# A change to a kernel

A Trainium2 kernel in Tile. Each change is traced through the code before it is run; then its result is given, and at the end why.

## The inputs

From the reference program:

~~~python
D_MODEL = 2048
BATCH = 1
SEQ = 256
DEPTH = 1
CHUNK = 64
Q_BLOCK = 128
SB_HEAD_DIM = 128
SB_WIDTH = D_MODEL // 4
SB_HEADS = SB_WIDTH // SB_HEAD_DIM
FOX_HEAD_DIM = 128
FOX_WIDTH = D_MODEL // 4
FOX_HEADS = FOX_WIDTH // FOX_HEAD_DIM
RWKV_HEAD_DIM = 64
RWKV_WIDTH = D_MODEL // 2
RWKV_HEADS = RWKV_WIDTH // RWKV_HEAD_DIM
DECAY_LORA = 64
AAA_LORA = 64
GATE_LORA = 160
RWKV_IN = 3 * RWKV_WIDTH + DECAY_LORA + AAA_LORA + GATE_LORA
N_BRANCHES = 3
N_IN = 3 * SB_WIDTH + 3 * FOX_WIDTH + FOX_HEADS + RWKV_IN + N_BRANCHES * D_MODEL
D_FF = 4 * D_MODEL
RMS_EPS = 1e-6
RWKV_GN_EPS = 64e-5
kernel_name = 'hybrid_sb_fox_rwkv7_block'
_drawn_inputs = setup_inputs
def setup_inputs(seed: int = 0) -> dict:
    key = jax.random.key(seed)
    ks = jax.random.split(key, 24)
    L, D = DEPTH, D_MODEL
    def nrm(k, shape, scale):
        return jax.random.normal(k, shape, jnp.float32) * scale
    return {
        'x': nrm(ks[0], (BATCH, SEQ, D), 1.0),
        'norm_mix_pre': 1.0 + nrm(ks[1], (L, D), 0.05),
        'norm_mix_post': 1.0 + nrm(ks[2], (L, D), 0.05),
        'norm_mlp_pre': 1.0 + nrm(ks[3], (L, D), 0.05),
        'norm_mlp_post': 1.0 + nrm(ks[4], (L, D), 0.05),
        'w_in': nrm(ks[5], (L, D, N_IN), D ** -0.5),
        'b_forget': 1.0 + nrm(ks[6], (L, FOX_HEADS), 0.5),
        'rwkv_mu': jax.random.uniform(ks[7], (L, RWKV_IN), jnp.float32),
        'rwkv_w0': nrm(ks[8], (L, RWKV_WIDTH), 0.5),
        'rwkv_w_up': nrm(ks[9], (L, DECAY_LORA, RWKV_WIDTH), 0.5 * DECAY_LORA ** -0.5),
        'rwkv_a0': nrm(ks[10], (L, RWKV_WIDTH), 0.1),
        'rwkv_a_up': nrm(ks[11], (L, AAA_LORA, RWKV_WIDTH), 0.5 * AAA_LORA ** -0.5),
        'rwkv_g_up': nrm(ks[12], (L, GATE_LORA, RWKV_WIDTH), GATE_LORA ** -0.5),
        'rwkv_k_k': 0.85 + nrm(ks[13], (L, RWKV_WIDTH), 0.05),
        'rwkv_k_a': 1.0 + nrm(ks[14], (L, RWKV_WIDTH), 0.05),
        'rwkv_r_k': nrm(ks[15], (L, RWKV_HEADS, RWKV_HEAD_DIM), 0.1),
        'rwkv_ln_w': 1.0 + nrm(ks[16], (L, RWKV_WIDTH), 0.05),
        'rwkv_ln_b': nrm(ks[17], (L, RWKV_WIDTH), 0.01),
        'w_branch_a': nrm(ks[18], (L, SB_WIDTH, D), SB_WIDTH ** -0.5),
        'w_branch_b': nrm(ks[19], (L, FOX_WIDTH, D), FOX_WIDTH ** -0.5),
        'w_branch_c': nrm(ks[20], (L, RWKV_WIDTH, D), RWKV_WIDTH ** -0.5),
        'w_out': nrm(ks[21], (L, D, D), D ** -0.5),
        'w_mlp_up': nrm(ks[22], (L, D, D_FF), D ** -0.5),
        'w_mlp_down': nrm(ks[23], (L, D_FF, D), D_FF ** -0.5),
    }
def setup_inputs(seed=0):
    import zlib
    import numpy as np
    out = dict(_drawn_inputs(seed))
    spreads = {}
    factors = {'rwkv_k_k': 52.361, 'rwkv_ln_w': 2.799, 'rwkv_ln_b': 25.048}
    for name, (base, spread) in spreads.items():
        noise = np.random.default_rng([zlib.crc32(name.encode()), seed]).standard_normal(out[name].shape)
        drawn = base * np.exp(spread * noise) if base else spread * noise
        out[name] = __import__('jax').numpy.asarray(drawn.astype(out[name].dtype))
    for name, factor in factors.items():
        out[name] = (out[name] * factor).astype(out[name].dtype)
    return out
~~~

## The kernel

This version passes the check below. Parts that the changes do not touch are left out, as marked.

~~~python
import itertools
import math
from contextlib import ExitStack
import numpy as np
import concourse.bass as bass
import concourse.tile as tile
from concourse import mybir
from concourse._compat import with_exitstack
F32 = mybir.dt.float32
F32R = mybir.dt.float32r
AF = mybir.ActivationFunctionType
ALU = mybir.AluOpType
AX = mybir.AxisListType
PSUM = bass.MemoryType.PSUM
T = 256
D = 2048
KT = 16
# ... lines 18 to 35 left out
for _n, _w in (("ident", 128), ("ones", 128), ("bones", 128), ("trig", 128), ("cen", 128),
# ... lines 37 to 42 left out
def hybrid_block(ctx, tc, xt, x, gains, params, consts, lora, gup, wst, out):
    nc = tc.nc
    V, A, G, PE = nc.vector, nc.scalar, nc.gpsimd, nc.tensor
# ... lines 46 to 52 left out
    def nm(s):
        uid[0] += 1
        return f"{s}_{uid[0]}"
    def gps():
        return pg.tile([128, 512], F32, tag="gps", name=nm("gps"), bufs=4)
    def mps():
        return pm.tile([128, 512], F32, tag="mps", name=nm("mps"), bufs=4)
# ... lines 60 to 73 left out
    def CR(name):
        c0 = CC[name][0] - 128
        return cr[:, c0:c0 + 128]
    def twice(o, w, hi, lo):
        PE.matmul(o, w, hi, start=True, stop=False)
        PE.matmul(o, w, lo, start=False, stop=True)
    def P(name, i=0, r=slice(0, 128)):
        return par[r, PC[name] + i:PC[name] + i + 1]
    done = {}
# ... lines 83 to 88 left out
    def step():
        if mix[0] is None or fin[0] or (wait[0] is not None and wait[0] not in done):
# ... lines 91 to 97 left out
        if isinstance(r, tuple):
# ... lines 99 to 102 left out
            if r[0] == "stage":
                hold[0] = r[2] if len(r) > 2 else 2.0
            return r[0] != "stage"
# ... lines 106 to 131 left out
    def wsplit(raw, n=None, now=True):
# ... lines 133 to 135 left out
        wq.append((hi, lo))
        low = lambda: V.tensor_tensor(lo, raw, hi.bitcast(F32), ALU.subtract)
# ... lines 138 to 145 left out
    def gemm(ps, hi, lo, pks, first, last, tick=lambda: None):
# ... lines 147 to 157 left out
        ps = gps()
# ... lines 159 to 162 left out
    def tok(pks, lag=1, mid=(), cols=((0, 512),), pre=None):
        ps = [gps(), gps()]
# ... lines 165 to 173 left out
        for k0 in range(0, n, 2):
# ... lines 175 to 177 left out
            if k0 >= n - 2 * lag:
                prod(hl, k0, 0)
                kept.append((hl, k0))
# ... lines 181 to 193 left out
        for a, b in cols:
            for i, (hl, k0) in enumerate(kept):
# ... lines 196 to 205 left out
    def split(src, dst, scale=None):
        if scale is None:
            A.activation(dst[:, 0:T], src, AF.Copy)
            V.tensor_tensor(dst[:, T:], src, dst[:, 0:T].bitcast(F32), ALU.subtract)
        else:
            ins = A.activation(dst[:, 0:T], src, AF.Copy, scale=scale)
            V.scalar_tensor_tensor(dst[:, T:], src, scale, dst[:, 0:T].bitcast(F32), ALU.mult, ALU.subtract)
# ... lines 213 to 216 left out
        A.activation(y, t, AF.Exp, scale=-0.5)
# ... lines 218 to 224 left out
    rp = p1.enter_context(tc.tile_pool(name="rp", bufs=1))
# ... lines 226 to 228 left out
        return rp.tile([128, T], F32, tag="g1", name=nm("g1"), bufs=21)
    z = tmp()
    G.memset(z, 0.0)
# ... lines 232 to 235 left out
    G.memset(dum, 0.0)
# ... lines 237 to 263 left out
    for i, v in enumerate((CE, GN_EPS, -0.5, 0.5)):
        G.memset(cst[:, i:i + 1], v)
# ... lines 266 to 270 left out
    ps = mps()
# ... lines 272 to 275 left out
    def xsplit(k):
        if k < 6:
            u = rp.tile([128, 512], F32R, tag="BK", name=nm("xpk"), bufs=8)
        elif k < 11:
            u = rp.tile([128, 512], F32R, tag="AX", name=nm("xpk"), bufs=5)
# ... lines 281 to 283 left out
        xpk.append(u)
# ... lines 285 to 307 left out
    def part(u, q, lo):
        hi, raw = w[u, q][0], rawq[u, q]
        if lo:
            V.tensor_tensor(w[u, q][1], raw, hi.bitcast(F32), ALU.subtract)
# ... lines 312 to 376 left out
    side.append(lambda: const(ones, consts[:, 128:128 + NR]))
    side.append(rounded)
    side.append(lambda: const(con, consts[:, 128 + NR:]))
    wpos[0] = 8
    def norm():
        ps = mps()
# ... lines 383 to 395 left out
    def column():
        ps = mps()
# ... lines 398 to 410 left out
    for h, n in enumerate((0, 0, 0, 0, 1, 3, 4, 3)):
        ps = qb[h] if h < 4 else unit(xpk)
        qk.append(g1())
# ... lines 414 to 425 left out
    def few():
        wz.append(rp.tile([128, KT, 64], F32, tag="m", name="wz", bufs=4))
# ... lines 428 to 432 left out
    side.append(few)
    done["sbq"], done["sbk"] = qk[:4], qk[4:]
    def sb_mix():
        yield ("need", "sb")
        q, k, v = done["sbq"], done["sbk"], done["sbv"]
# ... lines 438 to 441 left out
        for h in range(4):
            ps = mps()
# ... lines 444 to 446 left out
            yield ("stage", 0.1, 0.0) if h == 1 else 0.1
        for hp in range(2):
            hs = slice(2 * hp, 2 * hp + 2)
            V.tensor_scalar(m0[:, hs], z[:, hs], 0.0, None, ALU.min)
            V.scalar_tensor_tensor(t[:, hs], m0[:, hs], 2.0, z[:, hs], ALU.mult, ALU.subtract)
            A.activation(t[:, hs], t[:, hs], AF.Exp)
            yield 2.0
        A.activation(t, t, AF.Ln, bias=1.0)
        for hp in range(2):
            hs = slice(2 * hp, 2 * hp + 2)
            V.tensor_tensor(t[:, hs], m0[:, hs], t[:, hs], ALU.subtract)
            V.tensor_tensor(z[:, hs], t[:, hs], z[:, hs], ALU.subtract)
            for h in (2 * hp, 2 * hp + 1):
                for c in (0, 256):
                    G.tensor_tensor(z[:, h, c:c + 128], z[:, h, c:c + 128], C("mst"), ALU.mult)
            yield ("stage", 1.8, 2 + 6 * hp)
        for hp in range(2):
            hs = slice(2 * hp, 2 * hp + 2)
            for l in (zh, zl):
                l.append(rp.tile([128, 2, 384], F32R, tag="m", name=nm("zs"), bufs=4))
            A.activation(zh[hp], z[:, hs], AF.Copy)
            V.tensor_tensor(zl[hp], z[:, hs], zh[hp].bitcast(F32), ALU.subtract)
            yield ("stage", 0.9, 2)
        for hp in range(2):
            ps = mps()
            o = ps.rearrange("p (a b) -> p a b", a=2)
            PE.matmul(o, CR("trig"), zh[hp][:, :, 0:256], start=True, stop=False)
            PE.matmul(o, CR("trig"), zl[hp][:, :, 0:256], start=False, stop=False)
            PE.matmul(o[:, :, 128:256], CR("ones"), zh[hp][:, :, 256:384], start=False, stop=False)
            PE.matmul(o[:, :, 128:256], CR("ones"), zl[hp][:, :, 256:384], start=False, stop=True)
# ... lines 477 to 479 left out
        ps = mps()
        for hp in range(2):
            twice(ps[:, 256 * hp:256 * hp + 256].rearrange("p (a b) -> p a b", a=2), CR("trig"),
# ... lines 483 to 485 left out
        for hp in range(2):
            hs = slice(2 * hp, 2 * hp + 2)
            A.activation(m0[:, hs], m0[:, hs], AF.Exp)
            for h in (2 * hp, 2 * hp + 1):
                for c in (0, 256):
                    G.tensor_tensor(m0[:, h, c:c + 128], m0[:, h, c:c + 128], C("mst"), ALU.mult)
            yield ("stage", 0.2, 1 + 8 * hp)
        out = []
        for h in range(4):
            ps = mps()
# ... lines 496 to 499 left out
            out.append(y)
            yield 0.35
        done["ya"] = out
    def fox_mix():
        yield ("need", "fox")
        q, k, v, f = done["foxq"], done["foxk"], done["foxv"], done["zz"]
# ... lines 506 to 514 left out
        V.scalar_tensor_tensor(lf, m0, 2.0, lf, ALU.mult, ALU.subtract)
        A.activation(lf, lf, AF.Exp)
        A.activation(lf, lf, AF.Ln, bias=1.0)
        V.tensor_tensor(m0, m0, lf, ALU.subtract)
        G.memset(one, 1.0)
# ... lines 520 to 524 left out
        V.tensor_tensor(ls[R, 1, :], lf, ls[R, 0, :].bitcast(F32), ALU.subtract)
        yield ("stage", 3.0, 4)
        ps = mps()
# ... lines 528 to 533 left out
        for hp in range(2):
            ps = mps()
# ... lines 536 to 540 left out
        for h in range(4):
            ps = mps()
            PE.matmul(ps[:, 0:128], q[h][:, 0:128], k[h][:, 0:128], start=True, stop=True)
            PE.matmul(ps[:, 128:384], q[h][:, 128:256], k[h], start=True, stop=True)
            V.scalar_tensor_tensor(w[:, h, 0:128], ps[:, 0:128], ATT_SCALE, cb[:, h, 0:128], ALU.mult, ALU.subtract)
            V.scalar_tensor_tensor(w[:, h, 128:384], ps[:, 128:384], ATT_SCALE, cb[:, h, :], ALU.mult, ALU.subtract)
# ... lines 547 to 551 left out
        V.tensor_reduce(mx[:, 0:4], w[:, :, 0:128], AX.X, ALU.max)
        V.tensor_reduce(mx[:, 4:8], w[:, :, 128:384], AX.X, ALU.max)
# ... lines 554 to 559 left out
        yield ("stage", 0.1)
        V.reciprocal(ri, su)
        for h in range(4):
            V.tensor_scalar(w[:, h, 0:128], w[:, h, 0:128], ri[:, h:h + 1], None, ALU.mult)
            V.tensor_scalar(w[:, h, 128:384], w[:, h, 128:384], ri[:, 4 + h:5 + h], None, ALU.mult)
            yield ("stage" if h == 3 else "go", 0.4, 3)
        for hp in range(2):
            for h in (2 * hp, 2 * hp + 1):
                ps = mps()
# ... lines 569 to 571 left out
            yield ("stage", 0.2)
        out = []
        for hp in range(2):
            for h in (2 * hp, 2 * hp + 1):
                ps = mps()
# ... lines 577 to 580 left out
                out.append(y)
            yield ("stage", 0.8)
        done["yb"] = out
    def narrow():
        ps = gps()
# ... lines 586 to 589 left out
    def shift(ps, i, dst, n=128):
        b, t = tmp(), tmp()
        zp = rp.tile([128, T + 1], F32, tag="zp", name=nm("zp"), bufs=2)
        G.memset(zp[:, 0:1], 0.0)
# ... lines 594 to 603 left out
    def rwkv_lora():
        yield ("need", "lora")
        xl, sy, zz = done["zx"], done["zy"], done["zz"]
# ... lines 607 to 614 left out
        for t, src in ((xs, xl), (ss, sy)):
            A.activation(t[:, 0, :], src, AF.Copy)
            V.tensor_tensor(t[:, 1, :], src, t[:, 0, :].bitcast(F32), ALU.subtract)
        st = rp.tile([96, T], F32R, name="st")
        A.activation(st, zz[0:96], AF.Copy)
        V.tensor_tensor(st[64:96], zz[64:96], st[64:96].bitcast(F32), ALU.subtract)
        done["xl"], done["sy"], done["sz"] = xs, ss, st
        yield 2.4
    def pair(tag="AX", bufs=5):
        return rp.tile([128, 2, T], F32R, tag=tag, name=nm("hl"), bufs=bufs)
    def heads(ps, hi, lo):
        twice(ps, CR("bones"), *(t.rearrange("p a b -> p (a b)") for t in (hi, lo)))
    def rwkv_half(hf):
        PR = range(4 * hf, 4 * hf + 4)
        xl, sy, sz = done["xl"], done["sy"], done["sz"]
# ... lines 630 to 637 left out
        for i2 in range(2):
            hi, lo = pair(), pair()
            for i, p in enumerate(PR[2 * i2:2 * i2 + 2]):
                yield ("need", f"k{p}")
                kx[p] = done[f"k{p}"]
                s = tmp()
                A.activation(s, kx[p], AF.Square, scale=P("kk", p))
                A.activation(hi[:, i, :], s, AF.Copy)
                V.tensor_tensor(lo[:, i, :], s, hi[:, i, :].bitcast(F32), ALU.subtract)
            hls.append((hi, lo))
            yield 0.8
        A.activation(lor[0], lraw, AF.Copy)
        V.tensor_tensor(lor[1], lraw, lor[0].bitcast(F32), ALU.subtract)
        yield ("stage", 0.8, 3)
        pss = []
        for hi, lo in hls:
            pss.append(mps())
            heads(pss[-1], hi, lo)
        sc, sqs = B6[:, 4:6, :], []
        for i2, ps in enumerate(pss):
            sq = rp.tile([128, 2, T], F32, tag="AX", name=nm("sq"), bufs=5)
            V.tensor_scalar(sq, ps.rearrange("p (a b) -> p a b", a=2), 1e-24, None, ALU.max)
            A.activation(B6[:, 2 * i2:2 * i2 + 2, :], sq, AF.Ln, scale=float(2.0 ** 20))
            sqs.append(sq)
        yield ("stage", 1.0, 1)
        A.activation(B6[:, 0:2, :], B6[:, 0:2, :], AF.Exp, scale=-0.5)
        A.activation(B6[:, 2:4, :], B6[:, 2:4, :], AF.Exp, scale=-0.5)
        yield ("stage", 0.1, 1)
        for i2, sq in enumerate(sqs):
            ri = B6[:, 2 * i2:2 * i2 + 2, :]
            V.tensor_scalar(ri, ri, 1024.0, None, ALU.mult)
            V.tensor_tensor(sc, ri, ri, ALU.mult)
            yield 1.2
            V.tensor_tensor(sc, sc, sq, ALU.mult)
            V.tensor_scalar(sc, sc, -0.5, 1.5, ALU.mult, ALU.add)
            V.tensor_tensor(ri, ri, sc, ALU.mult)
            yield 1.9
        SC = rp.tile([128, 32, 128], F32, tag="SC", name=nm("SC"), bufs=1)
        At, Bt, Kt, Xt, bon = {}, {}, {}, {}, {}
        ecol = rp.tile([128, 4, 4], F32, tag="ecol", name=nm("ecol"), bufs=2)
        kps, low = {}, []
        def gates(i, p):
            if i % 2 == 0:
                low[:] = mps(), mps()
                for u in range(2):
                    c = 128 * (i + u)
                    for n, (a, b) in enumerate(((0, 0), (0, 1), (1, 0))):
                        for o, r in zip(low, (slice(0, 64), slice(64, 128))):
                            PE.matmul(o[:, T * u:T * u + T], lor[a][r, c:c + 128], xl[r, b, :], start=n == 0,
                                      stop=n == 2)
            ps, ps2 = (o[:, T * (i % 2):T * (i % 2) + T] for o in low)
            lw = rp.tile([128, T], F32, tag="lw", name=nm("lw"), bufs=1)
            c = rp.tile([128, T], F32, tag="cs", name=nm("cs"), bufs=1)
            th = rp.tile([128, T], F32, tag="tha", name=nm("tha"), bufs=1)
            em = rp.tile([128, T], F32, tag="em", name=nm("em"), bufs=1)
            ep = rp.tile([128, 4, 65], F32, tag="ep", name=nm("ep"), bufs=1)
            A.activation(lw, ps, AF.Tanh, scale=0.5, bias=wah[:, p:p + 1])
            A.activation(th, ps2, AF.Tanh, scale=0.5, bias=wah[:, 8 + p:9 + p])
            A.activation(lw, lw, AF.Identity, scale=CE, bias=cst[:, 0:1])
            V.tensor_tensor_scan(c, C("scan"), lw, 0.0, ALU.mult, ALU.add)
            yield ("stage", 0.7, 0.7)
            c4 = c.rearrange("p (c t) -> p c t", c=4)
            G.memset(ep[:, :, 0:1], 1.0)
            A.activation(ep[:, :, 1:65], c4, AF.Exp)
            A.activation(em, c, AF.Exp, scale=-1.0)
            G.tensor_copy(ecol[:, i, :], ep[:, :, 64])
            kp = g1()
            A.activation(kp, th, AF.Identity, scale=wah[:, 16 + p:17 + p], bias=oka[:, p:p + 1])
            V.tensor_tensor(kp, kp, kx[p], ALU.mult)
            kn[p] = rp.tile([128, T], F32, tag="kkr", name=nm("kkr"), bufs=1)
            V.scalar_tensor_tensor(kn[p], kx[p], P("kk", p), rin[i], ALU.mult, ALU.mult)
            V.scalar_tensor_tensor(th, th, 1.0, em, ALU.add, ALU.mult)
            At[p] = rp.tile([128, 4, 128], F32, tag="AX", name=nm("At"), bufs=5)
            Bt[p] = rp.tile([128, 4, 128], F32, tag="BK", name=nm("Bt"), bufs=8)
            kn4 = kn[p].rearrange("p (c t) -> p c t", c=4)
            G.tensor_tensor(Bt[p][:, :, 0:64], kn4, ep[:, :, 0:64], ALU.mult)
            V.scalar_tensor_tensor(At[p][:, :, 0:64], kn4, -0.5, th.rearrange("p (c t) -> p c t", c=4),
                                   ALU.mult, ALU.mult)
            V.tensor_tensor(At[p][:, :, 64:128], kp.rearrange("p (c t) -> p c t", c=4),
                            em.rearrange("p (c t) -> p c t", c=4), ALU.mult)
            yield 2.8
            yield ("need", f"r{p}")
            r = done[f"r{p}"]
            G.tensor_tensor(Bt[p][:, :, 64:128], r.rearrange("p (c t) -> p c t", c=4), ep[:, :, 1:65], ALU.mult)
            V.scalar_tensor_tensor(kp, r, P("rk", p), kp, ALU.mult, ALU.mult)
            t = kps[p] = pair("BK", 8)
# ... lines 724 to 734 stand in the diff
                for h in range(2):
                    hr = slice(64 * h, 64 * h + 64)
                    PE.matmul(pss[h][:, cc * 128:cc * 128 + 128], At[p][hr, cc, :], Bt[p][hr, cc, :],
                              start=True, stop=True)
            psk = mps()
            for cc in range(4):
# ... lines 741 to 746 stand in the diff
                                C("scm").unsqueeze(1).to_broadcast([128, 4, 128]), ALU.mult)
            Kt[p] = rp.tile([128, 4, 128], F32, tag="BK", name=nm("Kt"), bufs=8)
# ... lines 749 to 776 stand in the diff
        tp = rp.tile([64, T], F32, tag="kkr", name=nm("tp"), bufs=1)
        Tf = Ti.rearrange("p a b -> p (a b)")
        G.memset(Tf, 0.0)
        G.memset(Tf[:, 0:1024:33], 1.0)
        for b in range(2):
            br = slice(32 * b, 32 * b + 32)
            for c in (slice(0, 16), slice(16, 32)):
                V.transpose(out=U[br, c], in_=SC[br, :, 32 * b:32 * b + 32][:, :, c].rearrange("s l t -> s t l"))
                yield 1.0
        for s in range(31):
            n, m = 31 - s, s + 1
            t3 = tp[:, 0:n * m].rearrange("p (a b) -> p a b", a=n)
            V.tensor_tensor(t3, U[:, s + 1:32, s:s + 1].to_broadcast([64, n, m]),
                            Ti[:, s:s + 1, 0:m].to_broadcast([64, n, m]), ALU.mult)
            V.tensor_tensor(Ti[:, s + 1:32, 0:m], Ti[:, s + 1:32, 0:m], t3, ALU.add)
            yield 0.25 + n * m * 2.1e-3
        TW = rp.tile([64, 32, 32], F32, tag="b6", name=nm("TW"), bufs=1)
        for c in (slice(0, 16), slice(16, 32)):
            V.transpose(out=TW[0:32, :, c].rearrange("t l i -> t i l"), in_=Ti[0:32, :, c].rearrange("l t i -> l i t"))
            yield 1.0
        for b in range(2):
            br = slice(32 * b, 32 * b + 32)
            for c in (slice(0, 16), slice(16, 32)):
                V.transpose(out=SC[br, :, 32 * b:32 * b + 32][:, :, c].rearrange("i l t -> i t l"), in_=Ti[br, c])
                yield ("stage", 1.0, 0.5 + 3 * b * (c.start > 0))
        ps = mps()
        for j in range(32):
            PE.matmul(ps[32 * (j % 4):32 * (j % 4) + 32, j // 4 * 32:j // 4 * 32 + 32], SC[0:32, j, 32:64],
                      TW[0:32, j, :], start=True, stop=True)
        for g in range(4):
            A.activation(TW[32:64, g:32:4, :], ps[32 * g:32 * g + 32, 0:256].rearrange("p (a b) -> p a b", a=8), AF.Copy)
        yield ("stage", 0.2, 3)
        ps = mps()
        for j in range(32):
            PE.matmul(ps[32 * (j % 4):32 * (j % 4) + 32, j // 4 * 32:j // 4 * 32 + 32], TW[32:64, j, :],
                      SC[32:64, j, 32:64], start=True, stop=True)
        for g in range(4):
            A.activation(SC[0:32, g:32:4, 32:64], ps[32 * g:32 * g + 32, 0:256].rearrange("p (a b) -> p a b", a=8),
                         AF.Copy)
        yield ("stage", 0.2, 2)
        Pb = rp.tile([128, 4, 128], F32, tag="Pb", name=nm("Pb"), bufs=1)
        G.memset(Pb, 0.0)
        y = {p: g1() for p in PR}
        HC = (slice(0, 64), slice(64, 128))
        for c in range(4):
            sls = [[i * 8 + h * 4 + c for h in range(2)] for i in range(4)]
            co = [slice(64 * i, 64 * i + 64) for i in range(4)]
            psr = mps()
            if c:
                for i, p in enumerate(PR):
                    for hc in HC:
                        PE.matmul(psr[hc, co[i]], Bt[p][:, c, 0:64], Pb[:, i, hc], start=i == 0, stop=False,
                                  skip_group_check=True)
            for i, p in enumerate(PR):
                for h, hc in enumerate(HC):
                    PE.matmul(psr[hc, co[i]], SC[:, sls[i][h], 0:64], Xt[p][:, c, hc],
                              start=c == 0 and i == 0, stop=True, skip_group_check=True)
            rhs = rp.tile([64, 4, 128], F32, tag="rh", name=nm("rh"), bufs=1)
            for hc in HC:
                A.activation(rhs[:, :, hc], psr[hc, 0:T].rearrange("p (a b) -> p a b", a=4), AF.Copy)
            yield ("stage", 0.9, 1)
            pso = [mps(), mps()]
            for i in range(4):
                for h, hc in enumerate(HC):
                    PE.matmul(pso[i // 2][hc, co[i]], SC[0:64, sls[i][h], 0:64], rhs[:, i, hc], start=True, stop=True)
            for i, p in enumerate(PR):
                for hc in HC:
                    if i < 2:
                        V.tensor_copy(Xt[p][0:64, c, hc], pso[0][hc, co[i]])
                    else:
                        A.activation(Xt[p][0:64, c, hc], pso[1][hc, co[i]], AF.Copy)
            yield ("stage", 0.9, 1)
            psy = mps()
            if c:
                for i, p in enumerate(PR):
                    for hc in HC:
                        PE.matmul(psy[hc, co[i]], Pb[:, i, hc], Bt[p][:, c, 64:128], start=i == 0, stop=False,
                                  skip_group_check=True)
            if c < 3:
                psp = mps()
                for i, p in enumerate(PR):
                    for hc in HC:
                        PE.matmul(psp[hc, co[i]], Kt[p][:, c, hc], Xt[p][:, c, hc], start=True, stop=True)
            for i, p in enumerate(PR):
                for h, hc in enumerate(HC):
                    PE.matmul(psy[hc, co[i]], Xt[p][:, c, hc], SC[:, sls[i][h], 64:128],
# ... lines 863 to 870 left out
            for i, p in enumerate(PR):
                A.activation(y[p][:, c * 64:c * 64 + 64], psy[:, co[i]], AF.Copy)
            yield ("stage", 1.5, 1.7)
        for i2 in range(2):
            gq = rp.tile([128, 2, T], F32, tag="gup", name=nm("gup"), bufs=1)
            cs = slice(128 * PR[2 * i2], 128 * PR[2 * i2] + T)
# ... lines 877 to 880 left out
            gs, gt = pair(), pair("BK", 8)
            A.activation(gs[:, 0, :], gq[:, 0, :], AF.Copy)
            V.tensor_tensor(gs[:, 1, :], gq[:, 0, :], gs[:, 0, :].bitcast(F32), ALU.subtract)
            A.activation(gt[0:96, 0, :], gq[0:96, 1, :], AF.Copy)
            V.tensor_tensor(gt[32:64, 0, :], gq[32:64, 1, :], gt[32:64, 0, :].bitcast(F32), ALU.subtract)
            B6 = rp.tile([128, 6, T], F32, tag="b6", name=nm("gn"), bufs=1)
            var, ri, sc = B6[:, 0:2, :], B6[:, 2:4, :], B6[:, 4:6, :]
            for i in range(2):
                A.activation(sc[:, i, :], y[PR[2 * i2 + i]], AF.Square)
            hi, lo = pair(), pair()
            A.activation(hi, sc, AF.Copy)
            V.tensor_tensor(lo, sc, hi.bitcast(F32), ALU.subtract)
            yield ("stage", 0.1, 2.5)
            ps = mps()
            heads(ps, hi, lo)
            psg = [mps(), mps()]
            for i in range(2):
                o, c = psg[i][:, 0:T], slice(128 * i, 128 * i + 128)
                for n, (a, b) in enumerate(((0, 0), (0, 1), (1, 0))):
# ... lines 900 to 902 left out
            yield ("stage", 0.1, 0)
            for _ in power(ri, var, sc):
                yield ("stage", 0.1, 1)
            newton(ri, var, sc)
            yield 2.2
            for i in range(2):
                p = PR[2 * i2 + i]
# ... lines 910 to 922 left out
    def vtok(sb):
        vs = []
        for tt, ps in enumerate(tok(xpk if sb else upk)):
# ... lines 926 to 930 left out
            vs.append(v)
        return vs
    for br in ("sb", "fox"):
        for s in ("q", "k"):
# ... lines 935 to 937 left out
            for h in range(4):
# ... lines 939 to 941 left out
                lst.append(t)
            done[br + s] = lst
        done[br + "v"] = vtok(br == "sb")
        done[br] = True
        for i, nme, n in ((0, "zx", 128), (1, "zy", 128)) if br == "fox" else ((2, "zz", 36),):
# ... lines 947 to 950 left out
            done[nme] = z
    done["lora"] = True
    for hf in range(2):
        for s, mo in (("k", MU_K), ("r", MU_R), ("v", MU_V)):
            for p in range(4 * hf, 4 * hf + 4):
# ... lines 956 to 958 left out
                done[f"{s}{p}"] = d
    while "yb" not in done:
        assert step() or not fin[0]
    ya, yb = done["ya"], done["yb"]
    def gate(tag="th", bufs=3):
        ths = []
        for ps in tok(upk):
            th = rp.tile([128, 512], F32, tag=tag, name=nm("th"), bufs=bufs)
            A.activation(th, ps, AF.Tanh, scale=0.5)
            ths.append(th)
        return ths
    def branch(ys, ths, m, first, pre=None):
        for tt, ps in enumerate(tok(ys, pre=pre)):
# ... lines 972 to 979 left out
    for g in range(4):
# ... lines 981 to 983 left out
        ms.append(m)
# ... lines 985 to 991 left out
    each.append(cut)
# ... lines 993 to 1002 left out
    def turn(g, j):
        ps = mps()
# ... lines 1005 to 1028 left out
    def rstd_of(ss, eps, sums):
        if sums is None:
            sums = cpool.tile([128, 1], F32, name=nm("ssum"))
            V.tensor_reduce(sums, ss[:, 0:3], AX.X, ALU.add)
# ... lines 1033 to 1036 left out
        G.tensor_tensor(r, r, cst[:, 2:3], ALU.pow)
# ... lines 1038 to 1043 left out
    for c in range(0, D, 512):
        for tt in range(2):
            loads.append(lambda tt=tt, c=c: nc.sync.dma_start(out=x1[tt][:, c:c + 512],
# ... lines 1047 to 1051 left out
    def add_mixed(tt, c, w):
        V.scalar_tensor_tensor(x1[tt][:, c:c + w], mg[tt][:, c:c + w], r2[tt], x1[tt][:, c:c + w], ALU.mult, ALU.add)
        G.dma_start(out=out[128 * tt:128 * tt + 128, c:c + w], in_=x1[tt][:, c:c + w])
# ... lines 1055 to 1061 left out
    def more(now=True):
        n = wpos[0]
        low = wsplit(wraw(), n, now)
        uw.append(wq.pop())
        return low
    def turn(tt, b):
        trs[tt, b] = mps()
# ... lines 1069 to 1071 left out
    def cut(tt, *bs):
        for low in range(2):
            for b in bs:
                for i in range(4):
                    k = 4 * b + i
                    if len(upk2) == k:
                        upk2.append(pk())
                    hi, lo = (upk2[k][:, c + 128 * tt:c + 128 * tt + 128] for c in (0, T))
                    src = trs[tt, b][:, 128 * i:128 * i + 128]
                    if low:
                        V.scalar_tensor_tensor(lo, src, P("g3", k), hi.bitcast(F32), ALU.mult, ALU.subtract)
# ... lines 1083 to 1099 left out
    for g in range(4):
# ... lines 1101 to 1107 left out
        for tt, ps in enumerate(itertools.chain(lead, wo) if g == 0 else tok(mpk, 6, mid) if g == 3 else tok(mpk)):
            A.activation(junk(), ps, AF.Square, accum_out=ss2[:, tt, g:g + 1])
            if g == 3:
                r2.append(rstd_of(ss2[:, tt, :], EPS, sum2[tt]))
            V.tensor_tensor(mg[tt][:, gs], ps, g2[g], ALU.mult)
            if g == 2:
                sum2.append(rstd_of(ss2[:, tt, :], EPS, None))
# ... lines 1115 to 1195 left out
    def up(j):
        ps = [None]
        def run(hl, half):
# ... lines 1199 to 1201 left out
            if half:
                posts.append(lambda: hidden(j, ps[0]))
# ... lines 1204 to 1206 left out
    def forms(m):
        h = hid.pop(m)
        s = p3.tile([128, 4, 128], F32, tag="sfm", name=nm("sfm"), bufs=1)
        V.tensor_tensor(s[:, 0:2], h[:, 0:4:2], h[:, 3:4].to_broadcast([128, 2, 128]), ALU.subtract)
        V.tensor_tensor(s[:, 2], h[:, 0], s[:, 1], ALU.add)
        V.tensor_tensor(s[:, 3], s[:, 2], h[:, 1], ALU.subtract)
# ... lines 1213 to 1215 left out
        V.tensor_tensor(lo[:, 0:3], h[:, 0:3], hi[:, 0:3].bitcast(F32), ALU.subtract)
        V.tensor_tensor(lo[:, 3:7], s, hi[:, 3:7].bitcast(F32), ALU.subtract)
        fmh[m], fml[m] = hi, lo
    def down(q, sb):
# ... lines 1220 to 1225 left out
        def prep(f, d):
            def add(a, b):
                V.tensor_tensor(R[d, a], R[d, a], R[d, b], ALU.add)
            def dma_add(a, b):
                G.dma_start(out=R[d, a], in_=R[d, b], accum_op=ALU.add)
# ... lines 1231 to 1241 left out
        def run(f, d, hl):
            if d == d0:
                Q[f] = gps() if f in (3, 7, 1) else mps()
# ... lines 1245 to 1252 left out
        def acc(y, p, op=ALU.add):
            sums.append(lambda: V.tensor_tensor(y, y, p, op))
        def first(y, p, op=ALU.add):
            if q == 0:
                sums.append(lambda: A.activation(y, p, AF.Copy, scale=1.0 if op == ALU.add else -1.0))
            else:
                acc(y, p, op)
        def post(f):
            if f == 3:
                first(y12, Q[3], ALU.subtract)
            elif f == 1:
                first(y11, Q[1])
            elif f == 6:
                v = vx["v"] = junk()
                posts.append(lambda: A.activation(v, Q[6], AF.Copy))
                acc(v, Q[1], ALU.subtract)
                acc(y12, v)
                acc(v, Q[7], ALU.subtract)
# ... lines 1271 to 1273 left out
            elif f == 5:
                acc(y12, Q[5], ALU.subtract)
                acc(y22, Q[5], ALU.subtract)
            elif f == 4:
                first(y21, Q[4])
                acc(y21, vx["v"], ALU.subtract)
# ... lines 1280 to 1292 left out
    def split3(m):
        h = hid.pop(m)
        for i in range(2):
# ... lines 1296 to 1299 left out
            V.tensor_tensor(t[:, T:].rearrange("p (s t) -> p s t", s=2), src, hi.bitcast(F32), ALU.subtract)
            hp[2 * m + i] = t
    def later(m):
        f = forms if m < 2 * LAST else split3
        return (None, lambda _: posts.append(lambda: f(m)), 0)
# ... lines 1305 to 1337 left out
    for q in range(len(SIZES)):
        for sb in range(2):
            for d, F in enumerate(down(q, sb)):
# ... lines 1341 to 1351 left out
    work.append((None, lambda _: first3(), 0))
# ... lines 1353 to 1361 left out
    def back(tt, c):
        x1b[tt, c] = pk().bitcast(F32)
        with tc.issue_after(rawdma[0].ins):
            G.dma_start(out=x1b[tt, c], in_=out[128 * tt:128 * tt + 128, 512 * c:512 * c + 512])
    def moment(tt, c):
        A.activation(junk(), x1b[tt, c], AF.Square, accum_out=ss3[:, tt, c:c + 1])
        if c == 3:
            e = cpool.tile([128, 2], F32, name=nm("eps4"))
            V.tensor_reduce(e[:, 0:1], ss3[:, tt, :], AX.X, ALU.add)
# ... lines 1371 to 1373 left out
            eps4.append(e[:, 1:2])
# ... lines 1375 to 1386 left out
    for g in range(3):
        ahead[0] = 3 if g else 2
        gs = slice(512 * g, 512 * g + 512)
        for tt, ps in enumerate(tok(hp)):
# ... lines 1391 to 1394 left out
            if g == 2:
                e = cpool.tile([128, 1], F32, name=nm("ssum"))
                V.tensor_reduce(e, ss4[:, tt, 0:3], AX.X, ALU.add)
                V.tensor_scalar(e, e, eps4[tt], None, ALU.add)
                sum4.append(e)
# ... lines 1400 to 1403 left out
    def root(tt):
        V.tensor_scalar(sum4[tt], sum4[tt], float(D), None, ALU.mult)
        G.tensor_tensor(yl[tt][:, 512:513], sum4[tt], cst[:, 3:4], ALU.pow)
# ... lines 1407 to 1412 left out
    def factor(tt):
        r4 = cpool.tile([128, 1], F32, name=nm("rs"))
        G.tensor_tensor(r4, last4[:, tt, 1:2], cst[:, 2:3], ALU.pow)
# ... lines 1416 to 1489 left out
def _consts():
    i = np.arange(128)
    same = (i[:, None] // 64 == i[None, :] // 64)
    c = {
# ... lines 1494 to 1499 left out
        "cen": np.eye(128) - same / 64.0,
# ... lines 1501 to 1535 left out
def kernel(**inputs):
# ... lines 1537 to 1540 left out
    for name, a in _arrays(inputs).items():
        a = np.ascontiguousarray(a)
        arrays[f"in_{name}_dram"] = a
        args.append(nc.dram_tensor(f"in_{name}_dram", a.shape, mybir.dt.from_np(a.dtype),
                                   kind="ExternalInput").ap())
    args.append(nc.dram_tensor("out_0_dram", (T, D), F32, kind="ExternalOutput").ap())
# ... lines 1547 to 1551 left out
~~~

## The check

Each version is built for the chip and then run in the instruction-level simulator with its race detector on. The run must end, and the outputs must be finite and agree with the reference within bounds. A version can fail by a data race, a semaphore race, a deadlock, NaN or inf, wrong values, a read of memory that it has not written, or a refusal by the build. The simulator fills memory that was never written with NaN and refuses most reads of bytes that still belong to an earlier tile. Tile gives a tile its slot at its first write; tiles of one tag take their slots in the order in which the code first writes them, while other ready work may be reordered; a deadlock over slots is found when the kernel is built.

## Change 1, to the kernel above

~~~diff
--- before.py
+++ after.py
@@ -724,11 +724,27 @@
             A.activation(t[:, 0, :], kp, AF.Copy)
             V.tensor_tensor(t[:, 1, :], kp, t[:, 0, :].bitcast(F32), ALU.subtract)
             yield 1.4
+        vs = {}
+        def centre(p):
+            t = vs[p] = pair()
+            A.activation(t[:, 0, :], done[f"v{p}"], AF.Copy)
+            V.tensor_tensor(t[:, 1, :], done[f"v{p}"], t[:, 0, :].bitcast(F32), ALU.subtract)
+        def centred(p, ps):
+            for c2 in range(2):
+                for n in range(2):
+                    PE.matmul(ps[:, 128 * c2:128 * c2 + 128], vs[p][:, n, c2 * 128:c2 * 128 + 128], CR("cen"),
+                              start=n == 0, stop=n == 1)
+            Xt[p] = rp.tile([128, 4, 128], F32, tag="AX", name=nm("Xt"), bufs=5)
+            for b in range(2):
+                A.activation(Xt[p][64:128, b:4:2, :],
+                             ps[64 * b:64 * b + 64, 0:T].rearrange("p (c t) -> p c t", c=2), AF.Copy)
         for i, p in enumerate(PR):
             for j in ((0, 1), (2, 3), (), ())[i]:
                 yield from gates(j, PR[j])
             yield ("need", f"v{p}")
-            yield ("stage", 0.4, 2.5 if i == 0 else 0)
+            if i == 3:
+                centre(p)
+            yield ("stage", 0.4 if i < 3 else 0.8, 2.5 if i == 0 else 0)
             v, kp = done[f"v{p}"], kps[p]
             pss = [mps(), mps()]
             for cc in range(4):
@@ -741,6 +757,8 @@
                 PE.transpose(psk[:, cc * 128:cc * 128 + 128], At[p][:, cc, :], C("ident"))
             psb = mps()
             twice(psb[:, 0:T], CR("bones"), kp[:, 0, :], kp[:, 1, :])
+            if i:
+                centred(PR[i - 1], psb[:, T:])
             for h in range(2):
                 s0 = i * 8 + h * 4
                 V.tensor_tensor(SC[:, s0:s0 + 4, :], pss[h].rearrange("p (c t) -> p c t", c=4),
@@ -749,28 +767,10 @@
             A.activation(Kt[p], psk.rearrange("p (c t) -> p c t", c=4), AF.Copy)
             bon[p] = g1()
             V.tensor_tensor(bon[p], psb[:, 0:T], v, ALU.mult)
-            yield ("stage", 1.9, 3.5 if i == 0 else 2.0)
-        vs = []
-        for p in PR:
-            t = pair()
-            A.activation(t[:, 0, :], done[f"v{p}"], AF.Copy)
-            V.tensor_tensor(t[:, 1, :], done[f"v{p}"], t[:, 0, :].bitcast(F32), ALU.subtract)
-            vs.append(t)
-        yield ("stage", 1.7, 3)
-        pss = [mps(), mps()]
-        for i in range(4):
-            for c2 in range(2):
-                o = 256 * (i % 2) + 128 * c2
-                for n in range(2):
-                    PE.matmul(pss[i // 2][:, o:o + 128], vs[i][:, n, c2 * 128:c2 * 128 + 128], CR("cen"),
-                              start=n == 0, stop=n == 1)
-        for i, p in enumerate(PR):
-            Xt[p] = rp.tile([128, 4, 128], F32, tag="AX", name=nm("Xt"), bufs=5)
-            G.memset(Xt[p][0:64], 0.0)
-            for b in range(2):
-                A.activation(Xt[p][64:128, b:4:2, :],
-                             pss[i // 2][64 * b:64 * b + 64, 256 * (i % 2):256 * (i % 2) + 256]
-                             .rearrange("p (c t) -> p c t", c=2), AF.Copy)
+            if i < 3:
+                centre(p)
+            yield ("stage", 2.3 if i < 3 else 1.9, 3.5 if i == 0 else 2.0)
+        centred(PR[3], mps()[:, 0:T])
         yield ("stage", 0.2, 1)
         U = rp.tile([64, 32, 32], F32, tag="b6", name=nm("U"), bufs=1)
         Ti = rp.tile([64, 32, 32], F32, tag="Ti", name=nm("Ti"), bufs=1)
~~~

### Trace

1. The diff, hunk by hunk.
 - Hunk 1a adds `vs = {}`, `centre(p)` (an F32R pair in tag "AX", bufs 5, written by A and V) and `centred(p, ps)` (four matmuls into 256 columns of a PSUM tile, a new `Xt[p]` in "AX", two ACT copies into partitions 64:128).
 - Hunk 1b calls `centre(p)` before the stage yield for i == 3 and changes the yield numbers.
 - Hunk 2 calls `centred(PR[i - 1], psb[:, T:])` for i = 1, 2, 3, so the bank of `psb` also holds columns 256:512.
 - Hunk 3 calls `centre(p)` at the end of trips 0 to 2, removes the old block (four pairs, two mps tiles, 16 matmuls, the `G.memset(Xt[p][0:64], 0.0)` and the copies), and adds `centred(PR[3], mps()[:, 0:T])`.

2. Names and sources. `centre` reads `done[f"v{p}"]`. For i == 3 the call stands after `yield ("need", f"v{p}")`; for i < 3 it stands later in the same trip, so the value exists. `vs[PR[i-1]]` is filled in trip i-1 for i = 1, 2, 3, and `vs[PR[3]]` in trip 3 before its stage yield. Every key is written before `centred` reads it.

3. Could the five "AX" slots deadlock? First writes in code order are At0, At1 (gates in trip 0), vs0, then At2, At3 (gates in trip 1), Xt0, vs1, Xt1, vs2, vs3, Xt2, Xt3.
 - vs0: At0 has its last reads in trip 0's matmuls and transposes, all written earlier; with At0 and At1 held this is three.
 - At2, At3: At0 is done, so At1, vs0, At2, At3 make four.
 - Xt0: in trip 1 the transposes of At1 precede `centred`; even with At1 held, Xt0 makes five.
 - vs1: At1 and vs0 are done; At2, At3, Xt0, vs1 make four.
 - Trip 2: Xt1 makes five with At2 still held; vs2 follows once At2 and vs1 are free, giving At3, Xt0, Xt1, vs2.
 - Trip 3: vs3 makes five. Xt2 needs one more slot, and At3 is last read by the transposes of `psk`, which stand before `centred`; those do not depend on Xt2. After them five are live.
 - Xt3: vs2 is done, so Xt0, Xt1, Xt2, vs3, Xt3 make five.
 The allocations each find a slot whose release depends only on earlier instructions. No cycle shows in the printed order.

4. Does sharing the `psb` bank spoil the bones sum? `twice(psb[:, 0:T], ...)` runs start then stop, and both matmuls come before `centred`. Each of the two 128-column groups in `centred` starts with `start=n == 0`. The Trainium skill's PSUM page states that such a matmul clears status bits over the whole bank and quadrants but leaves data outside its output alone. The bones group is already complete, so nothing accumulates on it later. Groups c2 = 0 and c2 = 1 run one after the other, not interleaved. The finished sums survive.

5. Readers of that bank: V reads `psb[:, 0:T]` for `bon[p]`, A reads columns 256:512 for Xt. Two engines on one bank collide by the same page, but Tile serialises same-bank accesses of different engines within a tensor. That closes on Tile's bank tracking. Widths: 512 fp32 is 2 KiB, exactly one bank, and `ps[:, 0:T]` on `psb[:, T:]` covers columns 256:512, in bounds.

6. PSUM slots: trip i uses two for `pss`, one for `psk`, one for `psb`, four in all, as before; `centred` adds none in the loop. The trailing `mps()` takes a tile after all consumers of earlier ones are written. No new pressure.

7. Operand legality. The `vs` slices and `CR("cen")` are F32R operands of 128 columns, the same forms as in the removed matmuls. The ACT copy reads partitions 64b to 64b+63 of PSUM and writes 64:128 of SBUF, with dims [64, 2, 128] on both sides: `b:4:2` has 2 entries, and 256 columns split into 2 by 128. The shapes agree.

8. The removed block held `G.memset(Xt[p][0:64], 0.0)`. Who now writes partitions 0:64 of Xt? In `centred`, the only writes are to `Xt[p][64:128, b:4:2, :]`; b = 0 gives chunks 0 and 2, b = 1 gives 1 and 3. That fills the upper half for all four chunks and nothing of the lower half.

9. Which later line touches the lower half first? From the memset's old place down to the chunk loop the lines are printed (tp, Ti, U, TW, the SC transposes, Pb), and none names Xt. In the loop at c = 0: `if c:` is false, then for i = 0, h = 0, `PE.matmul(psr[hc, co[i]], SC[:, sls[i][h], 0:64], Xt[p][:, c, hc], ...)`. The moving operand is `Xt[p][:, 0, 0:64]`, all 128 partitions, so it includes partitions 0:64. The write that fills those rows, `V.tensor_copy(Xt[p][0:64, c, hc], pso[0][hc, co[i]])`, stands later in the trip, and depends on `rhs`, which comes from `psr` itself. So the read precedes every write.

10. Could the other factor hide it? `SC[:, sls[i][h], 0:64]` also uses all 128 partitions, and rows 0:64 of it hold solve data. Even a zero weight would not prevent the access; contraction over partitions reads them all. At a middle trip, c = 2, chunk 2's rows 0:64 are equally unwritten until that trip's copy, and the same holds at c = 3.

11. What lies in those bytes? The "AX" slots are 2 KiB per partition, and each was occupied before: the xpk units for k = 6 to 10, the `hi`, `lo` pairs, `sq`, the At and vs tiles. Xt0 takes a slot given up by one of them, so the lower-half bytes are another tile's leftovers. The simulator refuses such a read; had a slot been fresh, it would hold NaN.

12. Ranking. Slots, banks, names and shapes close in steps 2 to 7. The unwritten lower half in step 9 is met on every schedule, in the first `psr` matmul of the first half's chunk 0, before any output is formed. The forecast is a refused read of bytes that the new Xt tile never wrote.

Verdict before the run: it reads memory that it has not written, or goes out of bounds (chance of passing: 3 in 100).

### Result

The version read memory that it had not written, or went out of bounds.

~~~text
RuntimeError: Attempt to read data for sbuf tensor Xt_572_2876 (id: 523) accessed memory that's potentially conflicting with
  - At_449_2338 (line 710, id: 417)
~~~

## Trying a fix

Steps 8 and 9 found it: `Xt_572_2876` is the tile from `centred`, its lower half unwritten, and `At_449_2338`, line 710, is the earlier "AX" owner. The repair must zero partitions 0:64 before any `psr` matmul; `centred` covers all four pairs.

~~~diff
--- before.py
+++ after.py
@@ -736,4 +736,5 @@
                               start=n == 0, stop=n == 1)
             Xt[p] = rp.tile([128, 4, 128], F32, tag="AX", name=nm("Xt"), bufs=5)
+            G.memset(Xt[p][0:64], 0.0)
             for b in range(2):
                 A.activation(Xt[p][64:128, b:4:2, :],
~~~

The memset fills rows 0:64 of all four chunks and the two copies fill rows 64:128, so each `psr` matmul reads written bytes and adds zero from the lower half, as before the change. The memset becomes the tile's first write, on Pool, but the order of first writes in "AX" stays as step 3 counted it. The remaining risk is a slot deadlock through left-out lines or a second fault behind the refused read; both look small. Chance of passing: 90 in 100.

The patched version passed the check.

The pass confirms that zeroing rows 0:64 in `centred` cures the fault, and the build met no slot deadlock; the patched version was not run on a chip. It gives up only the dropped memset. The try says "must zero", which is too strong: contracting only rows 64:128 of `SC` and `Xt` in the `psr` matmuls is another place to mend, not tried, and would read no unwritten row.

## Why change 1 failed

The deciding rule, that most reads of bytes still belonging to an earlier tile are refused, a matmul's read here among them, comes from the check. Before the change, `G.memset(Xt[p][0:64], 0.0)` gave the lower rows a writer ahead of `psr`; zero is the value that its 128-row contraction needs.

A chip would be harmed too (not run). By the code, the lower rows of `SC` columns 0:64 receive transposes of `Ti`, whose diagonal is set to 1.0, so leftover `At` values would be summed into `psr`: wrong results without an error.

The trace in hindsight. Steps 8 and 9 decided it. Step 11 foresaw another tile's leftovers, At tiles among the candidates; the message confirms an At tile, but does not name the reading instruction, so the matmul at `c` = 0 is the likely reader. One count is false: step 6's "four in all" leaves out the two `mps()` tiles that `gates` takes in each of trips 0 and 1, which use six; the change does not touch those two, so that the loop takes no more tiles than before still holds. Recounted: step 3's slot sequence peaks at five of the five bufs; the removed block held 4 × 2 × 2 = 16 matmuls; slots are 2 × 256 × 4 = 4 × 128 × 4 = 2048 bytes. The first result settles step 3's deadlock doubt, since the program was built and ran up to this read. The pass of the patched version, with the same bank sharing, supports steps 4 and 5 in the simulator only. No second fault showed.

To carry over. When a change moves or rewrites a tile's allocation and fills, list every write of the removed lines, memsets included, and check that all the bytes that each later instruction reads have a writer before that read.
